# A change to a kernel

A Trainium2 kernel in Tile. Each change is traced through the code before it is run; then its result is given, and at the end why.

## The inputs

From the reference program:

~~~python
D_MODEL = 1024
BATCH = 1
SEQ = 1024
DEPTH = 2
N_MIXERS = 2
N_MLSTM_LAYERS = (DEPTH + N_MIXERS - 1) // N_MIXERS
N_ATTN_LAYERS = DEPTH // N_MIXERS
MLSTM_HEADS = 4
MLSTM_QK_DIM = D_MODEL // (2 * MLSTM_HEADS)
MLSTM_V_DIM = D_MODEL // MLSTM_HEADS
MLSTM_CHUNK = 128
MLSTM_N_GATES = 4 * MLSTM_HEADS
MLSTM_IN_WIDTH = 2 * MLSTM_HEADS * MLSTM_QK_DIM + 2 * D_MODEL + MLSTM_N_GATES
FGATE_BIAS_LO = 3.0
FGATE_BIAS_HI = 6.0
ATTN_HEAD_DIM = 64
ATTN_Q_HEADS = D_MODEL // ATTN_HEAD_DIM
ATTN_KV_HEADS = 4
ATTN_GROUP = ATTN_Q_HEADS // ATTN_KV_HEADS
WINDOW = 128
ATTN_BLOCK = 128
ATTN_IN_WIDTH = (ATTN_Q_HEADS + 2 * ATTN_KV_HEADS) * ATTN_HEAD_DIM
ROPE_THETA = 10000.0
D_FF = -(-(8 * D_MODEL) // (3 * 256)) * 256
EPS = 1e-6
kernel_name = "bidir_mlstm_swa_hybrid_trunk"
_drawn_inputs = setup_inputs
def setup_inputs(seed: int = 0) -> dict:
    key = jax.random.key(seed)
    ks = jax.random.split(key, 16)
    f32 = jnp.float32
    def w(k, shape, fan_in):
        return jax.random.normal(k, shape, f32) * (fan_in ** -0.5)
    x = jax.random.normal(ks[0], (BATCH, SEQ, D_MODEL), f32)
    positions = jnp.broadcast_to(jnp.arange(SEQ, dtype=jnp.int32), (BATCH, SEQ))
    norm_mix_w = 1.0 + 0.02 * jax.random.normal(ks[1], (DEPTH, D_MODEL), f32)
    norm_ffn_w = 1.0 + 0.02 * jax.random.normal(ks[2], (DEPTH, D_MODEL), f32)
    norm_final_w = 1.0 + 0.02 * jax.random.normal(ks[3], (D_MODEL,), f32)
    mlstm_w_in = w(ks[4], (N_MLSTM_LAYERS, D_MODEL, MLSTM_IN_WIDTH), D_MODEL)
    fbias = jnp.linspace(FGATE_BIAS_LO, FGATE_BIAS_HI, MLSTM_HEADS, dtype=f32)
    base = jnp.stack([jnp.zeros_like(fbias), fbias, jnp.zeros_like(fbias), fbias], axis=0)
    mlstm_b_gate = (base[None] + 0.1 * jax.random.normal(ks[5], (N_MLSTM_LAYERS, 4, MLSTM_HEADS), f32)
                    ).reshape(N_MLSTM_LAYERS, MLSTM_N_GATES)
    mlstm_norm_w = 1.0 + 0.02 * jax.random.normal(ks[6], (N_MLSTM_LAYERS, D_MODEL), f32)
    mlstm_w_out = w(ks[7], (N_MLSTM_LAYERS, D_MODEL, D_MODEL), D_MODEL)
    attn_w_in = w(ks[8], (N_ATTN_LAYERS, D_MODEL, ATTN_IN_WIDTH), D_MODEL)
    attn_sink = 0.5 * jax.random.normal(ks[9], (N_ATTN_LAYERS, ATTN_Q_HEADS), f32)
    attn_w_out = w(ks[10], (N_ATTN_LAYERS, ATTN_Q_HEADS * ATTN_HEAD_DIM, D_MODEL), ATTN_Q_HEADS * ATTN_HEAD_DIM)
    ffn_w_in = w(ks[11], (DEPTH, D_MODEL, 2 * D_FF), D_MODEL)
    ffn_w_out = w(ks[12], (DEPTH, D_FF, D_MODEL), D_FF)
    return {"x": x, "positions": positions, "norm_mix_w": norm_mix_w, "norm_ffn_w": norm_ffn_w,
            "norm_final_w": norm_final_w, "mlstm_w_in": mlstm_w_in, "mlstm_b_gate": mlstm_b_gate,
            "mlstm_norm_w": mlstm_norm_w, "mlstm_w_out": mlstm_w_out, "attn_w_in": attn_w_in,
            "attn_sink": attn_sink, "attn_w_out": attn_w_out, "ffn_w_in": ffn_w_in,
            "ffn_w_out": ffn_w_out}
def setup_inputs(seed=0):
    import zlib
    import numpy as np
    out = dict(_drawn_inputs(seed))
    spreads = {}
    factors = {'norm_ffn_w': 2.905,
     'norm_final_w': 8.987,
     'mlstm_norm_w': 4.691,
     'attn_sink': 64.0,
     'attn_w_in': 2.725,
     'attn_w_out': 2.731}
    for name, (base, spread) in spreads.items():
        noise = np.random.default_rng([zlib.crc32(name.encode()), seed]).standard_normal(out[name].shape)
        drawn = base * np.exp(spread * noise) if base else spread * noise
        out[name] = __import__('jax').numpy.asarray(drawn.astype(out[name].dtype))
    for name, factor in factors.items():
        out[name] = (out[name] * factor).astype(out[name].dtype)
    return out
~~~

## The kernel

This version passes the check below. Parts that the changes do not touch are left out, as marked.

~~~python
import math
from contextlib import ExitStack, contextmanager
from fractions import Fraction
import numpy as np
import concourse.bass as bass
import concourse.tile as tile
from concourse import mybir
from concourse._compat import with_exitstack
from concourse.masks import make_identity
F32 = mybir.dt.float32
F32R = mybir.dt.float32r
I32 = mybir.dt.int32
# ... lines 13 to 16 left out
P = 128
S = 1024
D = 1024
KT = D // P
HALF = 512
NH = 4
DV = 256
VX = DV + 2
NC = 8
# ... lines 26 to 29 left out
SLAB = 2 * S
UNIT = 1032
N_UNITS = 46
FF_CHUNKS = ((0, 6), (6, 14), (14, 22))
# ... lines 34 to 41 left out
    for _ in range(n):
# ... lines 43 to 47 left out
def weave(main, fill=()):
    n = 0
    for i, m in enumerate(main):
        m()
        while n < len(fill) * (i + 1) // len(main):
            fill[n]()
            n += 1
def three(pairs):
    return [(l[a], r[b]) for a, b in ((0, 0), (0, 1), (1, 0)) for l, r in pairs]
class Pair:
    def __init__(self, tiles):
        self.tiles = tiles
    def __getitem__(self, key):
        rows, cols = key
        a, b = cols.start or 0, cols.stop or SLAB
        i = a // S
        assert b <= (i + 1) * S, (a, b)
        return self.tiles[i][rows, a - i * S:b - i * S]
class Trunk:
    def __init__(self, ctx, tc, h):
# ... lines 68 to 71 left out
        self.sl = pool("sl", N_UNITS)
        dram = ctx.enter_context(tc.tile_pool(name="keep", bufs=1, space=DRAM))
        self.ykeep = [dram.tile([P, SLAB], F32, name=f"ykeep{i}") for i in range(6)]
        self.hkeep = [[dram.tile([P, S], F32, name=f"hkeep{i}_{f}") for f in range(NF)] for i in range(2)]
        self.gkeep = dram.tile([4, NH, S], F32, name="gkeep")
        self.xkeep = dram.tile([P, KT, S], F32, name="xkeep")
        self.rkeep = dram.tile([4, 64, P], F32, name="rkeep")
        self.bounce = [dram.tile([4, 4, 32, S], F32, name=f"bounce{i}") for i in range(5)]
        self.pending = None
        self.cut_tiles = []
        self.tiles = self.feed(self.sources())
    def nm(self, s):
        self.n += 1
        return f"{s}_{self.n}"
    @contextmanager
    def phase(self, name, n_t2, banks, spare=False):
        tc = self.tc
        with tc.tile_pool(name=name, bufs=2) as tmp:
            with tc.tile_pool(name=name + "p", bufs=2, space=PSUM) as ps:
                self.tmp, self.n_t2, self.ps, self.banks, self.spare = tmp, n_t2, ps, banks, spare
                yield
    def unit(self, dtype=F32, name="slab"):
        return self.sl.tile([P, UNIT], dtype, name=self.nm(name), tag="unit")[:, :S]
    def slab(self, dtype=F32, name="slab"):
        return Pair([self.unit(dtype, name) for _ in range(2)])
    def t(self, shape, dtype, tag, bufs):
        return self.tmp.tile(shape, dtype, name=self.nm(tag), tag=tag, bufs=bufs)
    def t2(self, dtype=F32):
        return self.t([P, HALF], dtype, "t2", self.n_t2)
    def bank(self, tag):
        return self.ps.tile([P, HALF], F32, name=self.nm(tag), tag=tag, bufs=self.banks[tag])
    def setup(self):
        nc, c = self.nc, self.const
        self.nw = c.tile([P, 6, KT], F32, name="nw")
        nc.sync.dma_start(self.nw, self.h["norms"])
        next(self.tiles)
        self.ident = c.tile([P, P], F32, name="ident")
        make_identity(nc, self.ident)
        self.ones_r = c.tile([P, P], F32R, name="ones")
        self.ones = self.ones_r.bitcast(F32)
        nc.vector.memset(self.ones, 1.0)
        self.mhalf = c.tile([P, NC], F32, name="mhalf")
        nc.vector.memset(self.mhalf, -0.5)
    def sources(self):
# ... lines 116 to 122 stand in the diff
        ffn = [[], []]
        for i in range(2):
            for f in range(NF):
                ffn[i] += cols(h["ffn_in"][i, f])
            for f0, f1 in FF_CHUNKS:
                ffn[i] += [h["ffn_out"][i, d, :, f0 * P:f1 * P] for d in range(KT)]
        att = []
        for u in range(6):
# ... lines 131 to 134 left out
    def feed(self, srcs):
        def load(i):
# ... lines 137 to 139 left out
            raw = self.unit(name="raw")[:, :n]
# ... lines 141 to 144 left out
        yield
        for j in range(1, AHEAD):
            load(j)
        for i in range(len(srcs)):
            load(i + AHEAD)
            yield ready.pop(0)
    def cut(self, fast=False):
        nc = self.nc
        r, n = next(self.tiles)
        hi, lo = self.unit(F32R, "wh")[:, :n], self.unit(F32R, "wl")[:, :n]
        m = n // 2 if fast else n
        for o in range(0, n, m):
            c = slice(o, o + m)
            nc.scalar.activation(hi[:, c], r[:, c], AF.Copy)
            (nc.vector if fast else nc.gpsimd).tensor_tensor(lo[:, c], r[:, c], hi[:, c].bitcast(F32), op=ALU.subtract)
        return hi, lo
    def w(self, fast=False):
        return self.cut_tiles.pop() if self.cut_tiles else self.cut(fast=fast)
# ... lines 163 to 165 left out
    def split(self, hi, lo, src, eng=None):
        self.nc.scalar.activation(hi, src, AF.Copy)
        (eng or self.nc.vector).tensor_tensor(lo, src, hi.bitcast(F32), op=ALU.subtract)
    def split_scaled(self, hi, lo, src, scale):
        self.nc.scalar.activation(hi, src, AF.Copy, scale=scale)
        self.nc.vector.scalar_tensor_tensor(
            lo, src, scale, hi.bitcast(F32), op0=ALU.mult, op1=ALU.subtract
        )
    def mm3(self, out, pairs, start=True, stop=True):
        jobs = three(pairs)
        for i, (l, r) in enumerate(jobs):
# ... lines 177 to 180 left out
    def product(self, pairs, done, n, rows=P, cols=HALF, bank="mm"):
        st = {}
        def part(i):
            if i == 0:
                p = pairs()
                st["ps"] = self.bank(bank)[:rows, :cols]
# ... lines 187 to 194 left out
    def load_x(self, src):
        self.x = [self.unit(name="x") for _ in range(KT)]
        for half in range(2):
            o = slice(half * HALF, (half + 1) * HALF)
            for d in range(KT):
                self.nc.sync.dma_start(self.x[d][:, o], src[:, d, o])
    def keep_x(self, d):
        self.nc.scalar.dma_start(self.xkeep[:, d, :], self.x[d])
    def xv(self, d, half):
        return self.x[d][:, half * HALF:(half + 1) * HALF]
    def xt(self, d, t, n):
        return self.x[d][:, t:t + n]
    def norm_begin(self, which, kind="plain"):
        self.which = which
        self.seen = [0, 0]
        self.kind = kind
        self.R = self.const.tile([P, S], F32, name=self.nm("R"), tag="R", bufs=1)
        self.rcol = self.const.tile([P, NC], F32, name=self.nm("rcol"), tag="rcol", bufs=1)
        if kind == "plain":
            self.hn = [[None] * KT for _ in range(2)]
# ... lines 215 to 219 left out
    def norm_split(self, d, half):
        if half == 0:
            for i, name in enumerate(("hnh", "hnl")):
                self.hn[i][d] = self.unit(F32R, name)
        self.split_scaled(*self.hnv(d, half), self.xv(d, half), self.nw[:, self.which, d:d + 1])
    def norm_square(self, d, half):
        nc = self.nc
        x, acc = self.xv(d, half), self.Rv(half)
        n = self.seen[half]
        self.seen[half] += 1
        if n == 0:
            nc.scalar.activation(acc, x, AF.Square)
            return
        sq = self.t2()
# ... lines 234 to 265 stand in the diff
        self.norm_square(d, half)
    def norm_forms(self, i):
        nc = self.nc
        V, A, G = nc.vector, nc.scalar, nc.gpsimd
        xa, xb = self.x[i], self.x[i + 4]
        wa, wb = (self.nw[:, self.which, d:d + 1] for d in (i, i + 4))
        lo_, hi_ = slice(0, HALF), slice(HALF, S)
        f1 = self.unit(F32R, "f1")
        self.split_scaled(f1[:, lo_], f1[:, hi_], xa[:, lo_], wa)
        pair = lambda n: (self.unit(F32R, n + "h"), self.unit(F32R, n + "l"))
# ... lines 276 to 278 left out
        ya = self.unit(name="ya")
        A.activation(ya, xa, AF.Copy, scale=wa)
        t12, t34 = self.unit(name="t12"), self.unit(name="t34")
        V.tensor_tensor(t12[:, lo_], ya[:, hi_], ya[:, lo_], op=ALU.subtract)
        V.scalar_tensor_tensor(t12[:, hi_], xb[:, hi_], wb, t12[:, lo_], op0=ALU.mult, op1=ALU.subtract)
        V.scalar_tensor_tensor(t34[:, lo_], xb[:, hi_], wb, ya[:, hi_], op0=ALU.mult, op1=ALU.subtract)
        V.scalar_tensor_tensor(t34[:, hi_], xb[:, lo_], wb, t12[:, hi_], op0=ALU.mult, op1=ALU.subtract)
        self.split(*f12, t12)
        f34 = pair("f34")
        self.split(*f34, t34)
        two = lambda f, c: (f[0][:, c], f[1][:, c])
        self.forms.append({
            "b11": (f1[:, lo_], f1[:, hi_]), "b21": two(f23, lo_), "b22": two(f23, hi_),
            "t1": two(f12, lo_), "t2": two(f12, hi_), "t3": two(f34, lo_), "t4": two(f34, hi_),
# ... lines 293 to 300 stand in the diff
            nc.vector.scalar_tensor_tensor(g, out, -0.5, out, op0=ALU.mult, op1=ALU.mult)
            nc.vector.tensor_tensor(g, g, v, op=ALU.mult)
            nc.vector.scalar_tensor_tensor(out, g, 1.5, out, op0=ALU.add, op1=ALU.mult)
    def norm_sums(self, half):
        nc = self.nc
        pss = self.bank("mx")
        acc = self.Rv(half)
        for j in range(4):
            nc.tensor.matmul(
                pss[:, j:j + 1], lhsT=acc[:, j * P:(j + 1) * P], rhs=self.ones[:, 0:1], start=True, stop=True
            )
# ... lines 312 to 328 stand in the diff
        self.spread(half * HALF, HALF)
    def last_add(self, d, t, n, po):
        nc = self.nc
        x = self.xt(d, t, n)
        nc.vector.tensor_tensor(x, x, po, op=ALU.add)
        acc = self.R[:, t:t + n]
        if d == 0:
            nc.scalar.activation(acc, x, AF.Square)
            return
        sq = self.t2()[:, :n]
        nc.scalar.activation(sq, x, AF.Square)
        if d < KT - 1:
            nc.gpsimd.tensor_tensor(acc, acc, sq, op=ALU.add)
        else:
            self.sq = sq
    def last_sums(self, t, n):
        nc = self.nc
        pss = self.bank("mx")
        m, c = n // P, t // P
        for j in range(m):
            o = slice(t + j * P, t + (j + 1) * P)
            nc.tensor.matmul(pss[:, j:j + 1], lhsT=self.R[:, o], rhs=self.ones[:, 0:1], start=True, stop=False)
            nc.tensor.matmul(
                pss[:, j:j + 1], lhsT=self.sq[:, j * P:(j + 1) * P], rhs=self.ones[:, 0:1], start=False, stop=True
            )
        self.rsqrt(self.rcol[:, c:c + m], pss[:, :m], D, "n", m)
    def last_out(self, t, n):
        nc = self.nc
        o = self.slab()
        m = SLAB // n
        o = [o] + [self.slab() for _ in range(KT // m - 1)]
        f = [o[k // m][:, k % m * n:(k % m + 1) * n] for k in range(KT)]
        w = [self.nw[:, self.which, k:k + 1] for k in range(KT)]
        late = (2, 5, 7)
        for k in late:
            nc.scalar.activation(f[k], self.xt(k, t, n), AF.Copy, scale=w[k])
        rb = self.spread(t, n)
        R = self.R[:, t:t + n]
        for k in range(KT):
            if k in late:
                nc.gpsimd.tensor_tensor(f[k], f[k], R, op=ALU.mult)
            else:
                nc.vector.scalar_tensor_tensor(f[k], self.xt(k, t, n), w[k], rb, op0=ALU.mult, op1=ALU.mult)
# ... lines 372 to 379 stand in the diff
    def Rv(self, half):
        return self.R[:, half * HALF:(half + 1) * HALF]
    def dense_pairs(self, w, half, m=P):
        hi, lo = w
        return [((hi[:, k * m:(k + 1) * m], lo[:, k * m:(k + 1) * m]), self.hnv(k, half)) for k in range(KT)]
    def dense(self, w, half, m=P, bank="mm"):
        box = []
        for f in self.product(lambda: self.dense_pairs(w, half, m), box.append, 1, rows=m, bank=bank):
            f()
        return box[0]
    def v_parts(self, done):
        st = {}
        def part(c, j, n, i):
            if (c, j, i) == (0, 0, 0):
                st["w"] = [self.w(True), self.w(True)]
            half, o = c // 4, (c % 4) * P
            if j == 0 and i == 0:
                st[c] = self.bank("mm")[:, :DV]
            w = st["w"][j]
            pairs = []
            for k in range(4):
                x, e = self.hnv(4 * j + k, half), k * DV
                pairs.append(((x[0][:, o:o + P], x[1][:, o:o + P]), (w[0][:, e:e + DV], w[1][:, e:e + DV])))
            jobs = three(pairs)
            for a in range(len(jobs) * i // n, len(jobs) * (i + 1) // n):
                l, r = jobs[a]
                self.nc.tensor.matmul(
                    st[c], lhsT=l, rhs=r, start=j == 0 and a == 0, stop=j == 1 and a == len(jobs) - 1
                )
            if j == 1 and i == n - 1:
                done(c, st[c])
        order = [(0, 0), (1, 0), (0, 1), (1, 1)] + [(c, j) for c in range(2, NC) for j in range(2)]
        return [lambda c=c, j=j, i=i: part(c, j, 2, i) for c, j in order for i in range(2)]
    def left(self):
        V = self.nc.vector
        g, u = next(self.tiles)[0], next(self.tiles)[0]
        lo_, hi_ = slice(0, HALF), slice(HALF, S)
        a11, a12, a21, a22 = g[:, lo_], g[:, hi_], u[:, lo_], u[:, hi_]
        wide = (lambda: self.t([P, S], F32, "s", 3)) if self.spare else (lambda: self.unit(name="s"))
        s12, s34 = wide(), wide()
        pair = lambda n: (self.unit(F32R, n + "h"), self.unit(F32R, n + "l"))
        two = lambda f, c: (f[0][:, c], f[1][:, c])
        out = {}
        def one():
# ... lines 424 to 427 left out
            V.tensor_tensor(s12[:, hi_], s12[:, lo_], a11, op=ALU.subtract)
        def two_():
            V.tensor_tensor(s34[:, lo_], a11, a21, op=ALU.subtract)
            V.tensor_tensor(s34[:, hi_], a12, s12[:, hi_], op=ALU.subtract)
# ... lines 432 to 438 left out
        def four():
            wd = self.unit(F32R, "wd")
# ... lines 441 to 443 left out
    def seven(self, out, ps, left, right, start=True, stop=True, ks=range(4)):
        jobs = []
        for k in ks:
            c = slice(k * P, (k + 1) * P)
            l, r = out[left], self.forms[k][right]
            jobs += three([((l[0][:, c], l[1][:, c]), r)])
        for j, (l, r) in enumerate(jobs):
            self.nc.tensor.matmul(
                ps, lhsT=l, rhs=r, start=start and j == 0, stop=stop and j == len(jobs) - 1, skip_group_check=True,
            )
    def ffn_up(self, i):
        nc = self.nc
        V, A, G = nc.vector, nc.scalar, nc.gpsimd
        cur, self.first = self.first, None
        self.hs = {}
        for f in range(NF):
# ... lines 460 to 464 left out
            hs = self.unit(name="hs")
            R0, R1 = self.Rv(0), self.Rv(1)
            rest = dict(start=False, ks=range(3, 4)) if f == 0 else {}
            if f == 0:
                pa, pe, pb, pc, pd = (self.bank("mm") for _ in range(5))
                for ps, l, r in ((pa, "a11", "b11"), (pe, "s4", "b22"), (pb, "s2", "t2"), (pc, "s1", "t1"), (pd, "a22", "t4")):
                    self.seven(cur, ps, l, r, stop=False, ks=range(3))
            else:
                pa = self.bank("mm")
            self.seven(cur, pa, "a11", "b11", **rest)
            p1 = self.t2()
            A.activation(p1, pa, AF.Copy)
# ... lines 477 to 483 stand in the diff
                pb = self.bank("mm")
            self.seven(cur, pb, "s2", "t2", **rest)
            u2 = self.t2()
# ... lines 487 to 494 stand in the diff
            A.activation(g0, g0, AF.Silu)
            G.tensor_tensor(g0, g0, R0, op=ALU.mult)
            V.tensor_tensor(u2, pe, u2, op=ALU.add)
            V.tensor_tensor(u2, u2, R1, op=ALU.mult)
            A.activation(u2, u2, AF.Silu)
            G.tensor_tensor(u2, u2, R1, op=ALU.mult)
            more()
            self.seven(cur, pb, "s3", "t3", start=False)
            u3 = self.t2()
            V.tensor_tensor(u3, pb, p1, op=ALU.add)
            c22 = self.t2()
# ... lines 506 to 508 left out
            if f:
                pd = self.bank("mm")
# ... lines 511 to 516 left out
    def hidden(self, i, f):
        raw = self.unit(name="hraw")
        self.nc.sync.dma_start(raw, self.hkeep[i][f])
        self.hs[f] = self.unit(F32R, "hh"), self.unit(F32R, "hl")
        self.split(*self.hs[f], raw)
    def ffn_down(self, i, which, final=False, spill=None, side=()):
        nc = self.nc
        V = nc.vector
# ... lines 525 to 529 left out
        self.load_x(self.xkeep)
        for ci, (f0, f1) in enumerate(FF_CHUNKS):
            last = ci == len(FF_CHUNKS) - 1
            if last:
                self.norm_begin(which, "final" if final else "plain")
            ahead = [] if last else list(range(*FF_CHUNKS[ci + 1]))
            def product(po, w, t, n):
                jobs = []
                for k in range(f1 - f0):
                    c = slice(k * P, (k + 1) * P)
                    jobs += three([((w[0][:, c], w[1][:, c]), tuple(h[:, t:t + n] for h in hs[f0 + k]))])
                for j, (l, r) in enumerate(jobs):
                    nc.tensor.matmul(po, lhsT=l, rhs=r, start=j == 0, stop=j == len(jobs) - 1)
            if last and final:
                ws = []
                parts = ((0, HALF), (HALF, 256), (HALF + 256, 256))
                for j, (t, n) in enumerate(parts):
                    for d in range(KT):
                        if j == 0:
                            ws.append(self.w())
                        po = self.bank("mm")[:, :n]
# ... lines 551 to 559 left out
            for d in range(KT):
                w = self.w()
                for half in range(2):
                    po = self.bank("mm")
# ... lines 564 to 566 left out
                    x = self.xv(d, half)
                    V.tensor_tensor(x, x, po, op=ALU.add)
                    if last:
# ... lines 570 to 572 left out
                if ci < 2:
                    for _ in range(3):
                        next(side, None)
                if last and spill is not None:
                    self.keep_x(d)
        self.norm_end()
    def out_pair(self, ys, last=False):
        nc = self.nc
        st = {}
        def piece(e, half):
            d = D_ORDER[e]
            def pairs():
                if e % 2 == 0 and half == 0:
                    st["w"] = self.w()
                if e % 2 == 1 and half == 0 and not (last and e == KT - 1):
# ... lines 588 to 590 left out
                return [
                    (
                        (w[0][:, c + (2 * j + k) * P:c + (2 * j + k + 1) * P], w[1][:, c + (2 * j + k) * P:c + (2 * j + k + 1) * P]),
                        (y[half][:, k * HALF:(k + 1) * HALF], y[half][:, S + k * HALF:S + (k + 1) * HALF]),
                    )
                    for j, y in enumerate(ys) for k in range(2)
                ]
            def done(po):
                x = self.xv(d, half)
# ... lines 600 to 613 stand in the diff
        raw = self.slab()
        for j in range(2):
            self.nc.sync.dma_start(raw[:, j * S:(j + 1) * S], kept[:, j * S:(j + 1) * S])
        def halves():
            for half in range(2):
                t = self.slab(F32R)
                for j in range(2):
                    o = j * HALF
                    self.split(
                        t[:, o:o + HALF], t[:, S + o:S + o + HALF],
                        raw[:, j * S + half * HALF:j * S + (half + 1) * HALF], self.nc.vector if j else self.nc.gpsimd,
                    )
                y.append(t)
        return halves
    def gates(self):
        nc, h, c = self.nc, self.h, self.rows_pool
        V, A, T = nc.vector, nc.scalar, nc.tensor
# ... lines 631 to 633 left out
        rows = self.rows_pool.tile([P, SLAB], F32R, name="rows")
        nc.gpsimd.memset(rows.bitcast(F32), 0.0)
        E = self.t2()[:, :P]
# ... lines 637 to 644 left out
        gr = self.slab()
        Q = 64
        yield
        ps = []
        for half in range(2):
            ps.append(self.dense(w, half, 16, "pn"))
            yield
        for half in range(2):
            d = gr[:16, half * HALF:(half + 1) * HALF]
            V.tensor_tensor(d, ps[half], self.Rv(half)[:16], op=ALU.mult)
            V.tensor_scalar(d, d, bg, None, op0=ALU.add)
        A.dma_start(self.gkeep.rearrange("k h s -> (k h) s"), gr[:16, :S])
        tl = self.slab()
        gi = iter(range(16))
        tile_ = lambda: (lambda o: tl[:Q, o * P:(o + 1) * P])(next(gi))
        I, F, a, e, z, z2, p, b, M, it = (tile_() for _ in range(10))
        for dst, j in ((F, 2), (I, 0)):
            nc.sync.dma_start(dst, self.gkeep[j:j + 2].rearrange("d h (c l) -> (d h c) l", l=P))
        yield
        V.scalar_tensor_tensor(a, F, -1.0, F, op0=ALU.mult, op1=ALU.max)
        A.activation(e, a, AF.Exp, scale=-1.0)
        V.tensor_scalar(a, e, 2.0, None, op0=ALU.add)
        V.reciprocal(z2, a)
        V.tensor_tensor(z, e, z2, op=ALU.mult)
        V.tensor_tensor(z2, z, z, op=ALU.mult)
# ... lines 670 to 672 left out
        V.scalar_tensor_tensor(p, p, 1.0, z, op0=ALU.add, op1=ALU.mult)
        V.tensor_scalar(F, F, 0.0, None, op0=ALU.min)
# ... lines 675 to 687 left out
        bl, cl, am, mp, ml, nml = (sm[:, j:j + 1] for j in range(6))
# ... lines 689 to 691 left out
        V.tensor_tensor(am, bl, cl, op=ALU.add)
        yield
        pt = self.bank("mx")
        T.transpose(pt[0:1, 0:Q], bl, self.ident[:Q, :Q])
        T.transpose(pt[0:1, Q:2 * Q], am, self.ident[:Q, :Q])
# ... lines 697 to 699 left out
        for k in range(2 * NH):
            f = slice(k * NC, (k + 1) * NC)
            d0, d1, o = (row[:, j * Q:(j + 1) * Q][:, f] for j in range(3))
            if k >= NH:
                d0, d1, o = d0[:, ::-1], d1[:, ::-1], o[:, ::-1]
            V.tensor_tensor_scan(o, d0, d1, 0.0, op0=ALU.add, op1=ALU.max)
        r3 = lambda j: row[:, j * Q:(j + 1) * Q].rearrange("p (k c) -> p k c", c=NC)
        V.tensor_copy(r3(3)[:, :NH, 1:NC], r3(2)[:, :NH, 0:NC - 1])
        V.tensor_copy(r3(3)[:, NH:, 0:NC - 1], r3(2)[:, NH:, 1:NC])
        yield
        pm = self.bank("mx")
        T.matmul(pm[:Q, 0:1], lhsT=row[:, 3 * Q:], rhs=self.ones[0:1, 0:1], start=True, stop=True)
        V.tensor_copy(mp, pm[:Q, 0:1])
        V.tensor_tensor(ml, mp, cl, op=ALU.max)
        V.tensor_scalar(nml, ml, -1.0, None, op0=ALU.mult)
        V.tensor_scalar(M, cm, mp, None, op0=ALU.max)
        rw = self.unit(F32R)[:Q, :4 * P].rearrange("p (j l) -> p j l", l=P)
        A.activation(rw[:, 0], M, AF.Copy, scale=-1.0)
        V.scalar_tensor_tensor(rw[:, 1], M, -1.0, rw[:, 0].bitcast(F32), op0=ALU.mult, op1=ALU.subtract)
# ... lines 719 to 721 left out
        for j in range(2):
            for d in range(2):
                r0 = 64 * j + 32 * d
                (nc.sync if d else A).dma_start(
                    rows[r0:r0 + NH].bitcast(F32).rearrange("h (j s) -> h j s", j=2),
                    self.rkeep[:, 32 * d:32 * d + 32].rearrange("(j i) (h c) l -> i h j (c l)", i=2, c=NC)[j],
                )
        self.nM, self.it = rows[:, :S], rows[:, S:]
        A.activation(u[:, 1], u[:, 0], AF.Exp, bias=nml)
        V.tensor_tensor(e, b, M, op=ALU.add)
        A.activation(u[:, 2], e, AF.Exp, scale=-1.0)
        yield
        pc = self.bank("mx")
        for j in range(3):
            T.transpose(pc[:, j * Q:(j + 1) * Q], u[:, j], self.ident[:Q, :Q])
# ... lines 737 to 739 left out
        A.activation(sp, mp, AF.Exp, bias=nml)
        V.tensor_scalar(e[:, :Q], self.ident[:Q, :Q], sp, None, op0=ALU.mult)
        pd = self.bank("mx")
        T.matmul(pd[:, :Q], lhsT=self.ones[:Q], rhs=e[:, :Q], start=True, stop=True)
        self.sp = c.tile([P, Q], F32, name="sp")
        V.tensor_copy(self.sp, pd[:, :Q])
    def cidx(self, c, d, hh):
        return 32 * d + hh * NC + c
    def m_in(self, hh, t):
        nc, h = self.nc, self.h
        V, A = nc.vector, nc.scalar
        st = {}
        def feature(unit, w, half):
            dst = lambda: t["qk" if unit == 0 else "so"][:, w * S + half * HALF:w * S + (half + 1) * HALF]
            def pairs():
# ... lines 755 to 764 stand in the diff
                        dst(), ps, 128.0 ** -0.5, self.Rv(half), op0=ALU.mult, op1=ALU.mult
                    )
                else:
                    V.tensor_tensor(dst(), ps, self.Rv(half), op=ALU.mult)
                if unit:
                    A.activation(dst(), dst(), AF.Sigmoid)
            return self.product(pairs, done, 8)
        def value(c, ps):
            if c == 0:
                t["vx"] = [[], []]
            if c % 4 == 0:
                for i, val in ((0, 1.0), (1, 0.0)):
                    vx = self.sl.tile([P, 4, VX], F32R, name=self.nm("vx"), tag="unit")
                    t["vx"][i].append(vx)
                    V.memset(vx[:, :, DV:DV + 1].bitcast(F32), val)
# ... lines 780 to 787 stand in the diff
        y = []
        def scores(half):
            if half == 0:
                st["s"] = [self.slab(F32R) for _ in range(2)]
            pst = self.bank("mx")
            q, k = st["qk"].tiles
            for cc in range(4):
                c = half * 4 + cc
# ... lines 796 to 799 left out
            for d in range(2):
                r = 32 * d + hh
                pm = self.bank("pk")
                T.matmul(
                    pm, lhsT=self.sel[:, r:r + 1].broadcast_to([P, P]),
                    rhs=self.nM[:, half * HALF:(half + 1) * HALF], start=True, stop=True,
                )
                w = self.t2()
                for cc in range(4):
                    c = half * 4 + cc
                    A.activation(
                        w[:, cc * P:(cc + 1) * P], pm[:, cc * P:(cc + 1) * P], AF.Exp,
                        bias=self.col[:, 0, self.cidx(c, d, hh):self.cidx(c, d, hh) + 1],
# ... lines 813 to 815 left out
                G.affine_select(
# ... lines 817 to 822 left out
                self.split(t[:, o:o + HALF], t[:, S + o:S + o + HALF], w, G)
        def prep(d, j):
            half = j ^ d
            q, k = st["qk"].tiles
            r = 32 * d + hh
            if d == 0:
                st["q"], st["k"] = self.slab(F32R), self.slab(F32R)
            o = d * HALF
            pi = self.bank("pn")
            T.matmul(
                pi, lhsT=self.sel[:, r:r + 1].broadcast_to([P, P]),
                rhs=self.it[:, half * HALF:(half + 1) * HALF], start=True, stop=True,
            )
            f = self.t2()
            V.tensor_tensor(f, q[:, half * HALF:(half + 1) * HALF], pi, op=ALU.mult)
            self.split(st["q"][:, o:o + HALF], st["q"][:, S + o:S + o + HALF], f, V)
            kt = k[:, half * HALF:(half + 1) * HALF]
            if j == 0:
                pk = self.bank("pk")
                for cc in range(4):
                    T.transpose(pk[:, cc * P:(cc + 1) * P], kt[:, cc * P:(cc + 1) * P], self.ident)
                A.activation(kt, pk, AF.Copy)
            f = self.t2()
# ... lines 846 to 850 left out
        cp = [None, None]
# ... lines 852 to 875 left out
        def step(s, d):
# ... lines 877 to 886 left out
            V.scalar_tensor_tensor(
                dn, pn[:, DV:DV + 1], -1.0, self.col[:, 2, self.cidx(c, d, hh):self.cidx(c, d, hh) + 1], op0=ALU.mult, op1=ALU.max
# ... lines 889 to 893 left out
            else:
                V.scalar_tensor_tensor(hc, pn[:, :DV], dn, hc, op0=ALU.mult, op1=ALU.add)
                if s == 4 and d == 0:
                    st["ss"] = self.t([P, NC], F32, "ss", 2)
                junk = self.t([P, DV], F32, "jk", 1)
                A.activation(junk, hc, AF.Square, accum_out=st["ss"][:, c:c + 1])
        def scale():
            st["rs"] = self.t([P, NC], F32, "rs", 2)
            self.rsqrt(st["rs"], st["ss"], DV, "m", NC)
        def finish(half, dv):
            hc = lambda c: st["h"][:, c * DV:(c + 1) * DV]
            so = st["so"]
            if dv == 0:
                if keep is None:
                    y.append(self.slab(F32R))
# ... lines 909 to 911 left out
            pt = self.bank("pn")
            for cc in range(4):
                c = half * 4 + cc
                T.transpose(pt[:, cc * P:(cc + 1) * P], hc(c)[:, dv * P:(dv + 1) * P], self.ident)
            f = self.t2()
            V.scalar_tensor_tensor(
                f, pt, self.nw[:, 5, 2 * hh + dv:2 * hh + dv + 1],
                so[:, dv * S + half * HALF:dv * S + (half + 1) * HALF], op0=ALU.mult, op1=ALU.mult,
            )
            if keep is None:
                o = dv * HALF
                self.split(y[half][:, o:o + HALF], y[half][:, S + o:S + o + HALF], f, G)
            else:
                nc.sync.dma_start(keep[:, dv * S + half * HALF:dv * S + (half + 1) * HALF], f)
        early = [lambda: scores(0), lambda: scores(1), lambda: prep(0, 0), lambda: prep(1, 0)]
        steps = []
        for s in range(NC):
            for d in range(2):
                if s == 4:
                    steps.append(lambda d=d: prep(d, 1))
                steps.append(lambda s=s, d=d: state(s, d))
            for d in range(2):
                steps.append(lambda s=s, d=d: step(s, d))
        late = [scale] + [lambda half=half, dv=dv: finish(half, dv) for half in range(2) for dv in range(2)]
        return early, steps, late, y
    def mlstm(self):
        nc, h = self.nc, self.h
        with ExitStack() as es:
            self.rows_pool = es.enter_context(self.tc.tile_pool(name="rows", bufs=1))
            es.enter_context(self.phase("m", 5, dict(mm=2, pn=2, pk=2, mx=2)))
            self.norm_begin(0)
            self.load_x(h["x"])
# ... lines 944 to 989 stand in the diff
        self.cos, self.sin, ang, kh, r1, kl = (self.unit() for _ in range(6))
        invf = self.const.tile([P, 1], F32, name="invf")
        nc.sync.dma_start(invf, self.h["invf"])
        pi = r1.bitcast(I32)
        nc.sync.dma_start(pi, self.h["pos"].broadcast_to([P, S]))
        V.tensor_copy(kl, pi)
        yield
        V.tensor_scalar(ang, kl, invf, None, op0=ALU.mult)
        yield
        V.tensor_scalar(kh, ang, 1.0 / (TWO_PI * 4096.0), MAGIC, op0=ALU.mult, op1=ALU.add)
        yield
        V.tensor_scalar(kh, kh, -MAGIC, 4096.0, op0=ALU.add, op1=ALU.mult)
        yield
        q = _pieces(9, 7)
        V.scalar_tensor_tensor(r1, kh, -q[0], ang, op0=ALU.mult, op1=ALU.add)
        yield
        for x in q[1:4]:
            V.scalar_tensor_tensor(r1, kh, -x, r1, op0=ALU.mult, op1=ALU.add)
            yield
        V.tensor_scalar(kl, r1, 1.0 / TWO_PI, MAGIC, op0=ALU.mult, op1=ALU.add)
        yield
        V.tensor_scalar(kl, kl, -MAGIC, None, op0=ALU.add)
        yield
# ... lines 1013 to 1016 left out
        for kk, x in seq:
            V.scalar_tensor_tensor(r, kk, -x, r, op0=ALU.mult, op1=ALU.add)
            yield
        lim = 3.1415925
        V.tensor_scalar(kl, r, lim, -lim, op0=ALU.min, op1=ALU.max)
        yield
        A.activation(self.sin, kl, AF.Sin)
        yield
        V.tensor_scalar(r1, r, 1.5707963267948966, None, op0=ALU.add)
        yield
        V.tensor_scalar(kh, r1, 3.141592653589793, -TWO_PI, op0=ALU.is_gt, op1=ALU.mult)
        yield
        V.tensor_tensor(r1, r1, kh, op=ALU.add)
        yield
        V.tensor_scalar(r1, r1, lim, -lim, op0=ALU.min, op1=ALU.max)
        yield
        A.activation(self.cos, r1, AF.Sin)
        yield
    def rope_in(self, u, scale, pre=None):
        nc = self.nc
        V, G = nc.vector, nc.gpsimd
        st = {"late": []}
        def first(half, p1):
            t = st[half] = self.slab()
# ... lines 1041 to 1044 left out
        def second(half, p2):
# ... lines 1046 to 1053 left out
            for j, src in ((0, a), (1, c)):
                hi, lo = (sp[:, (j + i) * HALF:(j + i + 1) * HALF] for i in (0, 2))
# ... lines 1056 to 1086 left out
        return sum((dense(w, half) for w in range(2) for half in range(2)), [])
# ... lines 1088 to 1102 left out
    def attn_values(self):
        def value(c, ps):
# ... lines 1105 to 1118 left out
    def attn_soft(self, g, b, st):
        nc = self.nc
        V, A, G, T = nc.vector, nc.scalar, nc.gpsimd, nc.tensor
# ... lines 1122 to 1153 left out
    def attn_tr(self, g, b, st):
        k0, nk = self.band(b)
        def block(t):
# ... lines 1157 to 1159 left out
            hi, lo = self.t2(F32R), self.t2(F32R)
# ... lines 1161 to 1163 left out
    def attn_pv(self, g, b, st):
        nc = self.nc
        V, A, G = nc.vector, nc.scalar, nc.gpsimd
# ... lines 1167 to 1192 left out
    def attn_setup(self):
        nc = self.nc
        V, G = nc.vector, nc.gpsimd
# ... lines 1196 to 1201 left out
        G.affine_select(
# ... lines 1203 to 1209 left out
    def attn(self):
        nc = self.nc
        def tables():
            for half in range(2):
                for tab in (self.cos, self.sin):
                    tb = tab[:, half * HALF:(half + 1) * HALF]
                    (nc.gpsimd if half else nc.vector).tensor_tensor(tb, tb, self.Rv(half), op=ALU.mult)
        with self.phase("a", 6, dict(mm=3, sc=2, tp=2, mx=1)):
            self.qst, self.ks, self.y23 = {}, {}, [[], []]
            weave(self.rope_in(1, -0.125, tables))
            weave(self.rope_in(0, None))
# ... lines 1221 to 1223 left out
            weave(values)
            units = [(g, b) for g in range(4) for b in range(NC)]
            n = len(units)
            st = [{} for _ in units]
            qs = sum((self.rope_in(1 + g, -0.125) for g in range(1, 4)), [])
            y01 = [[], []]
            outs = self.out_pair(y01)
# ... lines 1231 to 1235 left out
            backs = {}
            for i in range(n + 3):
# ... lines 1238 to 1242 left out
                if i % NC == 6 and i < n - NC:
                    g = i // NC + 1
                    main[-1] += [lambda: self.load_q(g), lambda: self.load_k(g)]
                for j in range(2):
                    if i == (13, NQ)[j]:
                        backs[j] = self.take_back(self.ykeep[3 + j], y01[j])
                    if i == (14, NQ + 1)[j]:
                        backs[j]()
                if i == NQ:
                    self.load_x(self.xkeep)
                (i0, n0), (i1, n1) = [(p, q) for p, q in zip(plan, plan[1:]) if p[0] <= i < q[0]][0]
                k = n0 + (n1 - n0) * (i + 1 - i0) // (i1 - i0)
                fill, nq = qs[nq:k], k
                if i > NQ:
                    k = len(outs) * (i - NQ) // (n + 2 - NQ)
                    fill, no = fill + outs[no:k], k
# ... lines 1259 to 1265 stand in the diff
        with self.phase("f0", 9, dict(mm=6, mx=2), True):
            self.attn_setup()
            self.ffn_up(0)
            self.ffn_down(0, 2, spill=self.xkeep, side=self.rope_tables())
        self.attn()
        with self.phase("f1", 9, dict(mm=6, mx=2), True):
            self.ffn_up(1)
            self.ffn_down(1, 4, final=True)
# ... lines 1274 to 1281 left out
def _pack_out(wo):
    w = wo.reshape(2, 4, P, KT, P)[:, :, :, list(D_ORDER)].reshape(2, 4, P, 2, 4, P).transpose(0, 3, 2, 4, 1, 5)
    return np.ascontiguousarray(w).reshape(4, P, 2 * D)
def arrange(inp):
    g = lambda n: np.asarray(inp[n])
    out = {}
    out["x"] = np.ascontiguousarray(g("x")[0].T.reshape(KT, P, S).transpose(1, 0, 2))
    out["pos"] = np.ascontiguousarray(g("positions").reshape(1, S))
    j = np.arange(P) % 32
    out["invf"] = (np.float64(10000.0) ** (-j / 32.0)).astype(np.float32).reshape(P, 1)
    col = lambda v: v.reshape(KT, P).T
    nm, nf = g("norm_mix_w"), g("norm_ffn_w")
    out["norms"] = np.ascontiguousarray(np.stack(
# ... lines 1295 to 1298 left out
    gw = w[:, 3072:].reshape(D, 4, 4)
# ... lines 1300 to 1302 left out
    out["m_gate"] = _pack(np.ascontiguousarray(gw[:, kinds].reshape(D, 16)))
    units = []
    for hh in range(NH):
        units.append(_two(w[:, hh * P:(hh + 1) * P], w[:, 512 + hh * P:512 + (hh + 1) * P]))
        o = 2048 + hh * DV
        units.append(_two(w[:, o:o + P], w[:, o + P:o + DV]))
        wv = w[:, 1024 + hh * DV:1024 + (hh + 1) * DV]
# ... lines 1310 to 1313 left out
    wq = w[:, :1024].reshape(D, 16, 2, 32)
    wk = w[:, 1024:1280].reshape(D, 4, 2, 32)
    wv = w[:, 1280:]
    ab = lambda t: _two(*(np.ascontiguousarray(t[:, :, i]).reshape(D, P) for i in range(2)))
# ... lines 1318 to 1321 left out
    out["sink"] = np.ascontiguousarray(np.broadcast_to(g("attn_sink"), (P, 16)))
    fi, fo = g("ffn_w_in"), g("ffn_w_out")
    out["ffn_in"] = np.ascontiguousarray(
        fi.reshape(2, KT, P, 2, NF, P).transpose(0, 4, 2, 3, 1, 5)
# ... lines 1326 to 1346 left out
~~~

## The check

Each version is built for the chip and then run in the instruction-level simulator with its race detector on. The run must end, and the outputs must be finite and agree with the reference within bounds. A version can fail by a data race, a semaphore race, a deadlock, NaN or inf, wrong values, a read of memory that it has not written, or a refusal by the build. The simulator fills memory that was never written with NaN and refuses most reads of bytes that still belong to an earlier tile. Tile gives a tile its slot at its first write; tiles of one tag take their slots in the order in which the code first writes them, while other ready work may be reordered; a deadlock over slots is found when the kernel is built.

## Change 1, to the kernel above

~~~diff
--- before.py
+++ after.py
@@ -116,7 +116,7 @@
         h = self.h
         cols = lambda src: [src[:, o:o + D] for o in range(0, src.shape[-1], D)]
         out = [h["m_gate"]]
-        for u in range(3 * NH):
+        for u in list(range(3 * NH - 2)) + [3 * NH - 1, 3 * NH - 2]:
             out += cols(h["m_in"][u])
         for u in range(4):
             out += cols(h["m_out"][u])
@@ -234,32 +234,41 @@
         nc.scalar.activation(sq, x, AF.Square)
         eng = nc.vector if n == KT - 1 else nc.gpsimd
         eng.tensor_tensor(acc, acc, sq, op=ALU.add)
-    def norm_square_row(self, d):
-        nc = self.nc
-        if not self.seen[0]:
-            nc.scalar.activation(self.R, self.x[d], AF.Square)
-        else:
-            sq = self.unit(name="sq")
-            nc.scalar.activation(sq, self.x[d], AF.Square)
-            nc.vector.tensor_tensor(self.R, self.R, sq, op=ALU.add)
-        self.seen = [n + 1 for n in self.seen]
-    def norm_direct(self, half):
-        nc = self.nc
-        V, G = nc.vector, nc.gpsimd
-        a, b = (self.slab() for _ in range(2))
+    def norm_columns(self, sq, t, n, first, last):
+        for j in range(n // P):
+            c = t // P + j
+            self.nc.tensor.matmul(
+                self.pss[:, c:c + 1], lhsT=sq[:, j * P:(j + 1) * P], rhs=self.ones[:, 0:1],
+                start=first, stop=last, skip_group_check=True,
+            )
+    def norm_square_pair(self, i):
+        nc = self.nc
+        if i == 0:
+            self.pss = self.bank("mx")
+        sq = [self.unit(name="sq") for _ in range(2)]
+        for q, d in zip(sq, (i, i + 4)):
+            nc.scalar.activation(q, self.x[d], AF.Square)
+        if i < 3:
+            nc.vector.tensor_tensor(sq[0], sq[0], sq[1], op=ALU.add)
+            sq = sq[:1]
+        for q in sq:
+            self.norm_columns(q, 0, S, i == 0, i == 3 and q is sq[-1])
+    def norm_half(self, half):
+        nc = self.nc
+        if half == 0:
+            self.pss = self.bank("mx")
         for d in range(KT):
-            x = self.xv(d, half)
-            sq = (b if d % 2 else a)[:, d // 2 * HALF:(d // 2 + 1) * HALF]
-            if half and d < 6:
-                nc.scalar.activation(sq, x, AF.Square)
-            else:
-                G.tensor_tensor(sq, x, x, op=ALU.mult)
-        V.tensor_tensor(a[:, :S], a[:, :S], b[:, :S], op=ALU.add)
-        G.tensor_tensor(a[:, S:], a[:, S:], b[:, S:], op=ALU.add)
-        yield
-        V.tensor_tensor(a[:, :S], a[:, :S], a[:, S:], op=ALU.add)
-        V.tensor_tensor(self.Rv(half), a[:, :HALF], a[:, HALF:S], op=ALU.add)
-        yield
+            self.norm_split(d, half)
+        sqs = [self.unit(name="sq") for _ in range(4)]
+        for d in range(KT):
+            o = d % 2 * HALF
+            nc.scalar.activation(sqs[d // 2][:, o:o + HALF], self.xv(d, half), AF.Square)
+        for j, q in enumerate(sqs):
+            nc.vector.tensor_tensor(q[:, :HALF], q[:, :HALF], q[:, HALF:], op=ALU.add)
+            self.norm_columns(q, half * HALF, HALF, j == 0, j == 3)
+    def norm_factors(self, t, n):
+        a, b = t // P, (t + n) // P
+        self.rsqrt(self.rcol[:, a:b], self.pss[:, a:b], D, "n", b - a)
     def norm_add(self, d, half):
         if self.kind == "plain":
             self.norm_split(d, half)
@@ -293,8 +302,7 @@
         })
     def rsqrt(self, out, ss, n, tag, w):
         nc = self.nc
-        v = self.t([P, w], F32, tag + "v", 2)
-        g = self.t([P, w], F32, tag + "g", 2)
+        v, g = (self.t([P, NC], F32, tag + x, 1)[:, :w] for x in "vg")
         nc.vector.tensor_scalar(v, ss, 1.0 / n, EPS, op0=ALU.mult, op1=ALU.add)
         nc.gpsimd.tensor_tensor(out, v, self.mhalf[:, :w], op=ALU.pow)
         for _ in range(2):
@@ -312,17 +320,13 @@
         self.rsqrt(self.rcol[:, half * 4:half * 4 + 4], pss[:, 0:4], D, "n", 4)
     def spread(self, t, n):
         nc = self.nc
-        hi, lo = (self.t2(F32R)[:, :n] for _ in range(2))
+        rb = self.bank("mx")[:, :n]
         for j in range(n // P):
-            o = slice(j * P, (j + 1) * P)
-            r = self.rcol[:, t // P + j:t // P + j + 1]
-            nc.vector.tensor_scalar(hi[:, o], self.ident, r, None, op0=ALU.mult)
-            nc.vector.scalar_tensor_tensor(
-                lo[:, o], self.ident, r, hi[:, o].bitcast(F32), op0=ALU.mult, op1=ALU.subtract
-            )
-        rb = self.bank("mx")[:, :n]
-        nc.tensor.matmul(rb, lhsT=self.ones_r, rhs=hi, start=True, stop=False)
-        nc.tensor.matmul(rb, lhsT=self.ones_r, rhs=lo, start=False, stop=True)
+            c = t // P + j
+            nc.tensor.matmul(
+                rb[:, j * P:(j + 1) * P], lhsT=self.rcol[:, c:c + 1].broadcast_to([P, P]), rhs=self.ident,
+                start=True, stop=True,
+            )
         nc.scalar.activation(self.R[:, t:t + n], rb, AF.Copy)
         return rb
     def norm_rows(self, half):
@@ -372,8 +376,10 @@
             (nc.scalar if k % 2 else nc.sync).dma_start(self.h["out"][:, k, t:t + n], f[k])
     def norm_end(self):
         sums = lambda: [self.norm_sums(half) for half in range(2)]
-        rows = lambda: [self.norm_rows(half) for half in range(2)]
-        self.pending = [sums, rows]
+        self.pending = [sums, self.norm_all_rows]
+    def norm_all_rows(self):
+        for half in range(2):
+            self.norm_rows(half)
     def settle(self):
         if self.pending:
             self.pending.pop(0)()
@@ -477,7 +483,6 @@
             if f:
                 pe = self.bank("mm")
             self.seven(cur, pe, "s4", "b22", **rest)
-            self.settle()
             more()
             self.seven(cur, pa, "a12", "b21", start=False)
             if f:
@@ -487,8 +492,8 @@
             V.tensor_tensor(u2, pb, p1, op=ALU.add)
             if f:
                 pc = self.bank("mm")
+            self.settle()
             self.seven(cur, pc, "s1", "t1", **rest)
-            self.settle()
             V.tensor_tensor(u2, pc, u2, op=ALU.add)
             g0 = self.t2()
             V.tensor_tensor(g0, pa, R0, op=ALU.mult)
@@ -600,14 +605,17 @@
                 nc.vector.tensor_tensor(x, x, po, op=ALU.add)
                 if last and e % 2 and half:
                     i = e // 2
-                    if i == 2:
+                    if i == 1:
                         self.first, todo = self.left()
                         for f in todo:
                             f()
                     self.norm_forms(i)
+                    self.norm_square_pair(i)
                     for k in (i, i + 4):
-                        self.norm_square_row(k)
                         self.keep_x(k)
+                    if i == 3:
+                        self.norm_factors(0, S)
+                        self.pending = [self.norm_all_rows]
             return self.product(pairs, done, 6)
         return sum((piece(e, half) for e in range(KT) for half in range(2)), [])
     def take_back(self, kept, y):
@@ -755,10 +763,10 @@
                 if w == 0 and half == 0:
                     t["qk" if unit == 0 else "so"] = self.slab()
                 if half == 0:
-                    st["w"] = self.w()
-                else:
+                    st[w] = self.w()
+                elif hh or unit or w:
                     self.ahead()
-                return self.dense_pairs(st["w"], half)
+                return self.dense_pairs(st[w], half)
             def done(ps):
                 if unit == 0 and w == 0:
                     V.scalar_tensor_tensor(
@@ -780,8 +788,11 @@
                     V.memset(vx[:, :, DV + 1:VX].bitcast(F32), 0.0)
             vx = [t["vx"][i][c // 4][:, c % 4, :DV] for i in range(2)]
             self.split_scaled(*vx, ps, self.rcol[:, c:c + 1])
-        fs = sum((feature(u, w, half) for u in range(2) for w in range(2) for half in range(2)), [])
-        return fs, self.v_parts(value)
+        order = [(u, w, half) for u in range(2) for w in range(2) for half in range(2)]
+        if hh == 0:
+            order[1], order[2] = order[2], order[1]
+        fs = [feature(*o) for o in order]
+        return sum(fs[:4], []), sum(fs[4:], []), self.v_parts(value)
     def m_mix(self, hh, st, keep):
         nc = self.nc
         V, A, G, T = nc.vector, nc.scalar, nc.gpsimd, nc.tensor
@@ -944,46 +955,39 @@
             gates = self.gates()
             next(gates)
             with self.tc.manual_schedule(engines={mybir.EngineType.Activation}):
-                sums = [self.norm_direct(half) for half in range(2)]
                 for half in range(2):
-                    for d in range(KT):
-                        self.norm_split(d, half)
-                        if half and d == 4:
-                            next(sums[0])
+                    self.norm_half(half)
                     next(gates)
-                    next(sums[half])
-                next(sums[1])
             st = [{} for _ in range(NH)]
             ins = [self.m_in(hh, st[hh]) for hh in range(NH)]
             mix = [self.m_mix(hh, st[hh], self.ykeep[hh] if hh < NH - 1 else None) for hh in range(NH)]
-            marks = (11, 16, 28, 36, 44)
-            norms = [lambda: self.norm_sums(0), lambda: self.norm_rows(0), lambda: self.norm_sums(1), lambda: self.norm_rows(1)]
-            for i, f in enumerate(ins[0][0]):
-                if i in (1, 3, 4, 7):
+            marks = (16, 20, 30, 38, 46)
+            norms = sum(([lambda h=h: self.norm_factors(h * HALF, HALF), lambda h=h: self.norm_rows(h)] for h in range(2)), [])
+            for i, f in enumerate(ins[0][0] + ins[0][1]):
+                if i in (1, 5, 9, 13):
                     norms.pop(0)()
                 if i in marks:
                     next(gates, None)
                 f()
-            weave(mix[0][0], ins[0][1])
+            weave(mix[0][0], ins[0][2])
             y01, y2 = [[], []], []
             for hh in range(NH):
                 early, steps, late, y = mix[hh]
                 if hh + 1 < NH:
-                    weave(steps, ins[hh + 1][0])
+                    weave(steps, ins[hh + 1][0] + (ins[hh + 1][1] if hh + 2 < NH else []))
                     nxt = mix[hh + 1][0]
                     both = [late[0], nxt[0], late[1], late[2], nxt[1], late[3], late[4], nxt[2], nxt[3]]
-                    weave(both, ins[hh + 1][1])
+                    weave(both, ins[hh + 1][2])
                 else:
                     backs = [self.take_back(self.ykeep[j], y01[j]) for j in range(2)]
                     self.load_x(h["x"])
                     back = lambda: self.take_back(self.ykeep[2], y2)()
                     idle = [lambda: None]
                     a, b = 4, 6
-                    weave(steps[:a] + backs + steps[a:b])
+                    weave(steps[:a] + backs + steps[a:b], ins[hh][1])
                     weave(steps[b:] + [back] + late[:1] + 4 * idle + late[1:] + 4 * idle, self.out_pair(y01))
             self.norm_begin(1, "forms")
             weave(self.out_pair([y2, y], True))
-            self.norm_end()
     def rope_tables(self):
         nc = self.nc
         V, A = nc.vector, nc.scalar
@@ -1259,7 +1263,6 @@
                 weave([lambda m=m: [f() for f in m] for m in main], fill)
             self.norm_begin(3, "forms")
             weave(self.out_pair(self.y23, True))
-            self.norm_end()
     def run(self):
         self.setup()
         self.mlstm()
~~~

### Trace

1. The hunks in order.
 - `sources`: the last two `m_in` entries swap to 11, 10.
 - `norm_columns`, `norm_square_pair` and `norm_half` replace two norm helpers. They use "unit" slots and one `mx` bank, `self.pss`, in columns 0 to 7.
 - `norm_factors` turns `self.pss` into `rcol`.
 - `rsqrt`: its tiles become [P, 8] with bufs=1.
 - `spread`: one broadcast matmul per 128 columns into an `mx` bank.
 - `norm_end` and `settle`: the pending list and its call points move.
 - `out_pair`: `left()` runs at i == 1, and the squares become pairs.
 - `m_in`: weights go under `st[w]`, head 0 is reordered, and three lists are returned.
 - `mlstm`: the schedule changes. Head 3's unit-1 features (`so`) move into head 3's own `steps` weave.

2. Source order. Does consumption match the swap? Heads 0 to 2 take qk, so, v. Head 3 takes `ins[3][0]` (qk, entry 9), `ins[3][2]` (v, entry 11), then `ins[3][1]` (so, entry 10). The new list ends 9, 11, 10. It matches.

3. `m_in` weights. Head 0 runs (0,0,0), (0,1,0), (0,0,1), (0,1,1). `st[0]` and `st[1]` are both written in the half-0 trips and read in the half-1 trips. The condition `elif hh or unit or w` skips `ahead` at (0,0,1), when both weights are already cut. Closed.

4. Is R written before the first `done`? `norm_factors(0)` runs at i=1 and `norm_rows(0)` at i=5. The first product has 8 parts and finishes at i=7, reading `Rv(0)`. `norm_rows(1)` runs at i=13, and the first half-1 product finishes at i=23. Order holds.

5. `mx` has 2 banks. `pss` takes one. `spread` at i=5 takes the other. At i=13 `spread` takes a third tile, after `norm_factors(1)` at i=9 made the last read of `pss`. No cycle there.

6. `spread`: out[m, n] = sum over k of rcol[k,c]·ident[k,n] = rcol[n,c] on every row. Both operands are F32 in SBUF and the output is F32 in PSUM; each 128-column piece is complete in one matmul, so later starts disturb no data. Legal and right.

7. `norm_columns`: do the groups survive each other? In `norm_half(0)`, j=0 issues four matmuls with `start=first` true, to columns 0, 1, 2, 3 of one bank. The Trainium skill's PSUM page states that a first_mm matmul clears the written bits of the whole 2 KiB bank on the quadrants written, and that a matmul without it overwrites where the bit is clear. After column 3's start, only column 3's bit is set. At j=1, `start` is false: columns 0, 1, 2 overwrite, column 3 adds. At j=2 and 3 all add. So columns 0 to 2 lose sq[0], the squares of d=0 and 1, a quarter of the sum; the factor is about 15% too large for 384 of 512 tokens. Half 1 repeats it. `norm_square_pair` has the same form: the i=0 starts over columns 0 to 7 leave only bit 7, and i=1 overwrites columns 0 to 6, losing d=0 and d=4. `skip_group_check=True` only silences the check. This gives finite wrong numbers if the kernel builds.

8. Unit slots in the last head. Before the change, the last reader of `hn` in this phase was head 3's `v_parts`, ahead of `load_x(h["x"])`. Now `weave(steps[:a] + backs + steps[a:b], ins[hh][1])` runs `dense_pairs(st[w], half)` after it, so all `hnv(k, half)` tiles stay live. Does 46 still hold them? Units live when the weave starts:
 - `hn`: 2 × 8 = 16.
 - `take_back` raw, written at the call: two slabs, 4 units.
 - `load_x`: 8.
 - `st["qk"]`: 2, still needed by `prep(d, 1)` at s = 4.
 - `st["s"]`: two slabs, 4.
 - `st["q"]`, `st["k"]`: 4.
 - `vx`: two lists of two, 4.
 That is 42, with no weights or feed tiles.

9. The fill. The main list is 4 + 2 + 2 = 8 entries and the fill is 4 products of 8 parts, so 4 parts follow each main entry. After main 0, the first `pairs()` obtains the weight: `hi, lo` take 2 units, giving 44. The feed loads `raw` through `self.unit` ahead of use, at least one unit held, giving 45 or more (AHEAD's value is left out). After main 1 the first product's `done` writes the first unit of the `so` slab, giving at least 46. `st["h"]`, whose allocation is left out, could only add.

10. Can anything free a slot first? Could the scheduler delay the x or raw DMAs? Tiles of one tag are first written in code order, and these precede the weights and `so`. Could raw be released? Its readers are the `halves` splits, at main entries 4 and 5, which write new `t` slabs of tag "unit" later in code than the first unit of `so`. Could `hn` be released? Its final readers are the later so products; these need `mm` banks drained by `done`, which writes `so`, and need w1's weights, also later in the tag order. Does qk free? Only after `prep(d, 1)` at steps index 16, beyond `steps[:6]`. s, q', k' and vx are read through the remaining steps. x is consumed by `out_pair` adds later still. Could the weight w0 be released? Its half-1 product follows `so` in the `done` chain: in `ins[3][1]` the half-1 trip also calls `ahead()`, which cuts two more units, again after the first unit of `so` in tag order, but its matmuls alone need no unit. If those drain from w0, 2 units return, making 44, and the first unit of `so` already counted.

11. Correcting step 10's last point: freeing w0 early would need the half-1 matmuls to run before `so` gets its slots. `ahead()` sits in that trip's `pairs()` ahead of the matmuls, yet its tiles need slots after the first unit of `so`; PE work does not depend on them by data. Even with w0 gone, placing the first unit of `so` leaves 42 + 1 + feed ≥ 1 = 44, and then the w1 weight pair needs 2 more: at least 46 again, before any `halves` write, and `st["h"]` or a further feed tile could only add. `so` cannot be freed until `finish`, and `hn` waits on w1. The cycle likely closes either way.

12. Other places. `rsqrt` with bufs=1: each v, g pair is finished before the next call. `settle` is now called once per `ffn_up` pass before the uses of R0, with one pending entry after `out_pair`; pass f=0 pops it before reading R0. The earlier `left()` moves wide tiles only.

13. Weighing. Two faults stand: the lost PSUM partial sums, met only in simulation, and the slot demand of at least 46, and likely more, against `N_UNITS = 46` in head 3, which is found at the build and so comes first. The slot count leans on some unseen lines, but these can mostly only add. Expected: a deadlock over "unit" slots; if the build somehow gets through, wrong values.

Verdict before the run: it deadlocks (chance of passing: 3 in 100).

### Result

The version deadlocked.

~~~text
DeadlockException: Deadlock detected!
Tile pn_698_4122 (needed by I-4123, InstMatmult from kernel.py::177) is waiting for a slot of tag 'pn' of pool 'mp' (bufs=2); all of that tag's slots are held by pn_671_3969, pn_677_3997.
Tile cp_696_4104 (needed by I-4106, InstActivation from kernel.py::167) is waiting for a slot of tag 'cp' of pool 'm' (bufs=6); all of that tag's slots are held by cp_658_3919, cp_659_3920, cp_667_3949, cp_668_3950, cp_689_4076, cp_690_4077.
Tile pk_721_4240 (needed by I-4241, InstMatmult from kernel.py::177) is waiting for a slot of tag 'pk' of pool 'mp' (bufs=2); all of that tag's slots are held by pk_706_4169, pk_718_4225.
Tile wl_664_3928 (needed by I-3930, InstTensorTensor from kernel.py::159) is waiting for a slot of tag 'unit' of pool 'sl' (bufs=46); all of that tag's slots are held by hnh_20_196, hnh_22_200, hnh_24_204, hnh_26_208, hnh_28_212, hnh_30_216, hnh_32_220, hnh_34_224, hnl_21_197, hnl_23_201, hnl_25_205, hnl_27_209, hnl_29_213, hnl_31_217, hnl_33_221, hnl_35_225, raw_572_3402, raw_594_3510, raw_662_3925, slab_487_3038, slab_488_3039, slab_599_3538, slab_600_3539, slab_601_3540, slab_602_3541, slab_629_3790, slab_630_3791, slab_631_3792, slab_632_3793, slab_643_3880, slab_644_3881, slab_645_3884, s [cut]
If the tiles on a line above must be live at the same time, raise bufs= for their tag or give some of them another tag.
  line 1345, in kernel: with tile.TileContext(nc) as tc:
~~~

## Trying a fix

Steps 8 to 11 found it: wl_664 is refused by all 46 "unit" slots, the 16 hnh/hnl tiles among them; the list is cut. The `so` products must finish before `load_x` and `take_back` claim 12 slots. Step 7's lost sums and an early `left()` are mended too.

~~~diff
--- before.py
+++ after.py
@@ -236,9 +236,11 @@
         eng.tensor_tensor(acc, acc, sq, op=ALU.add)
     def norm_columns(self, sq, t, n, first, last):
+        if first and t == 0:
+            self.nc.vector.memset(self.pss[:, :NC], 0.0)
         for j in range(n // P):
             c = t // P + j
             self.nc.tensor.matmul(
                 self.pss[:, c:c + 1], lhsT=sq[:, j * P:(j + 1) * P], rhs=self.ones[:, 0:1],
-                start=first, stop=last, skip_group_check=True,
+                start=False, stop=last, skip_group_check=True,
             )
     def norm_square_pair(self, i):
@@ -606,5 +608,5 @@
                 if last and e % 2 and half:
                     i = e // 2
-                    if i == 1:
+                    if i == 2:
                         self.first, todo = self.left()
                         for f in todo:
@@ -980,10 +982,11 @@
                     weave(both, ins[hh + 1][2])
                 else:
-                    backs = [self.take_back(self.ykeep[j], y01[j]) for j in range(2)]
-                    self.load_x(h["x"])
                     back = lambda: self.take_back(self.ykeep[2], y2)()
                     idle = [lambda: None]
                     a, b = 4, 6
-                    weave(steps[:a] + backs + steps[a:b], ins[hh][1])
+                    weave(steps[:a], ins[hh][1])
+                    backs = [self.take_back(self.ykeep[j], y01[j]) for j in range(2)]
+                    self.load_x(h["x"])
+                    weave(backs + steps[a:b])
                     weave(steps[b:] + [back] + late[:1] + 4 * idle + late[1:] + 4 * idle, self.out_pair(y01))
             self.norm_begin(1, "forms")
~~~

Without x and the kept raws, head 3 likely peaks near 41 units, and `hn` is released before they arrive. Zeroed columns with no start add correctly whatever the written bits. At i == 1 `left()` likely takes the last output weight, since only e == 5 cuts it ahead; i == 2 restores the order. The main risk is the final `out_pair`: its paired squares bring the count to about 46 of 46. Chance of passing: 72 in 100.

The patched version passed the check.

The run confirms that the build gets past the "unit" wait and the values agree; it was not run on a chip. The patch cures the fault, but the code no longer interleaves the last `so` products with `backs` and `steps[a:b]`. "must finish before `load_x` and `take_back`" is not shown for either one alone: the runs show only that the twelve units together were too many where they stood. The forecast's peaks and its order of weights lean on left-out lines. No run tested the memset or `i == 2` alone.

## Why change 1 failed

The deciding rule is the stated slot order: a tag's tiles are first written in code order, so a tile that waits for a slot also holds back every later tile of its tag, and with them the work that would free the holders. Before the change, all head-3 features and `v_parts` preceded `load_x(h["x"])`, so the last readers of `hn` needed no "unit" tile first written after `x`, and `hn` could always be released.

One more fault lay behind this one, and likely a second. By the Trainium skill's PSUM page, a start clears the written bits of the whole bank on its quadrants, so one start per column loses the neighbours' open sums; zeroed columns with no start add or overwrite to the same result on trn2. And `left()` takes tiles from the same feed as the weights, so it has to come after the last `m_out` weight has been taken.

On a chip. The build stops while the instructions are being ordered, so no program exists and nothing reaches a chip.

The trace in hindsight. The forecast of a deadlock was right. Steps 8 to 10 decided it. The result shows three feed tiles, so the stop came at the first weight's `lo`, before the `so` slab that step 9 used to reach 46. Its "at least one unit held" was a guess, but a true lower bound.

Step 12 is false: "The earlier `left()` moves wide tiles only". It also makes pairs and `wd` with `self.unit(F32R, ...)`, and in phase "m" the wide tiles are units too. It also calls `next(self.tiles)` twice. At `i == 1` the `m_out` weight for `e` = 6 and 7 has likely not been taken yet (the lines that take weights ahead are left out), so `left()` would take it in place of an `ffn_in` tile. Step 13's count of two faults therefore likely misses a third, which would give wrong values. The patched version returns to `i == 2`.

Step 7's fault was never run by itself. The patched version zeroes `self.pss[:, :NC]` once and starts no column, so it lacks it.

In step 10 only `prep(0, 1)` is at steps index 16; `prep(1, 1)`, after which qk frees, is at 18, which changes nothing there.

To carry over. When a change moves the last readers of long-lived tiles past new loads of the same tag, add up every live slot at that point, feed tiles included, and check whether the work that frees the holders needs the next tile or a later tile of the tag.
